# A change to a kernel

A Trainium2 kernel in raw Bass. Each change is traced through the code before it is run; then its result is given, and at the end why.

## The inputs

From the reference program:

~~~python
D_MODEL = 1024
BATCH = 1
SEQ = 1024
DEPTH = 2
DEC_BATCH = 8
DEC_SEQ = 16
PAST_LEN = 2048
CHUNK = 64
N_MIXERS = 2
N_CONV_LAYERS = (DEPTH + 1) // 2
N_HGRN_LAYERS = DEPTH // 2
CONV_K = 31
HG_HEADS = 8
HG_DK = D_MODEL // HG_HEADS
HG_DV = D_MODEL // HG_HEADS
HG_BLOCK = 16
D_FF = 2816
FFN_K = 3
EPS = 1e-6
kernel_name = 'hybrid_conformer_hgrn2_stream_step'
_drawn_inputs = setup_inputs
def setup_inputs(seed: int = 0) -> dict:
    key = jax.random.key(seed)
    ks = iter(jax.random.split(key, 32))
    def nrm(shape, scale):
        return jax.random.normal(next(ks), shape, jnp.float32) * scale
    D, F = D_MODEL, D_FF
    NC, NH = N_CONV_LAYERS, N_HGRN_LAYERS
    return {
        'x_prompt': nrm((BATCH, SEQ, D), 1.0),
        'x_sample': nrm((DEC_BATCH, DEC_SEQ, D), 1.0),
        'cache_conv': nrm((NC, DEC_BATCH, CONV_K - 1, D), 0.5),
        'state_hgrn': nrm((NH, DEC_BATCH, HG_HEADS, HG_DK, HG_DV), 0.5),
        'cache_ffn': nrm((DEPTH, DEC_BATCH, FFN_K - 1, 2 * F), 1.0),
        'norm_mix_w': 1.0 + nrm((DEPTH, D), 0.02),
        'norm_ffn_w': 1.0 + nrm((DEPTH, D), 0.02),
        'norm_final_w': 1.0 + nrm((D,), 0.02),
        'cv_w_pw1': nrm((NC, D, 2 * D), D ** -0.5),
        'cv_b_pw1': nrm((NC, 2 * D), 0.02),
        'cv_w_dw': nrm((NC, CONV_K, D), CONV_K ** -0.5),
        'cv_b_dw': nrm((NC, D), 0.02),
        'cv_ln_g': 1.0 + nrm((NC, D), 0.02),
        'cv_ln_b': nrm((NC, D), 0.02),
        'cv_w_pw2': nrm((NC, D, D), D ** -0.5),
        'cv_b_pw2': nrm((NC, D), 0.02),
        'hg_w_in': nrm((NH, D, 4 * D), D ** -0.5),
        'hg_lb_logits': nrm((NH, D), 0.5),
        'hg_norm_w': 1.0 + nrm((NH, D), 0.02),
        'hg_w_o': nrm((NH, D, D), D ** -0.5),
        'ff_w_up': nrm((DEPTH, D, 2 * F), D ** -0.5),
        'ff_b_up': nrm((DEPTH, 2 * F), 0.02),
        'ff_w_dw': nrm((DEPTH, FFN_K, 2 * F), FFN_K ** -0.5),
        'ff_b_dw': nrm((DEPTH, 2 * F), 0.02),
        'ff_w_down': nrm((DEPTH, F, D), F ** -0.5),
        'ff_b_down': nrm((DEPTH, D), 0.02),
    }
def setup_inputs(seed=0):
    import zlib
    import numpy as np
    out = dict(_drawn_inputs(seed))
    spreads = {}
    factors = {'norm_final_w': 8.2,
     'cv_ln_g': 2.974,
     'cv_ln_b': 3.327,
     'hg_norm_w': 22.359,
     'cv_b_pw2': 2.715,
     'ff_b_dw': 3.55,
     'ff_b_down': 2.781}
    for name, (base, spread) in spreads.items():
        noise = np.random.default_rng([zlib.crc32(name.encode()), seed]).standard_normal(out[name].shape)
        drawn = base * np.exp(spread * noise) if base else spread * noise
        out[name] = __import__('jax').numpy.asarray(drawn.astype(out[name].dtype))
    for name, factor in factors.items():
        out[name] = (out[name] * factor).astype(out[name].dtype)
    return out
~~~

## The kernel

This version passes the check below. Parts that the changes do not touch are left out, as marked.

~~~python
from contextlib import ExitStack
import concourse.bass as bass
from concourse import mybir
ALU = mybir.AluOpType
ACT = mybir.ActivationFunctionType
F32 = mybir.dt.float32
F32R = mybir.dt.float32r
U8 = mybir.dt.uint8
P = 128
D = 1024
SEQ = 1024
NB, NS = 8, 16
T = SEQ + NB * NS
KD = D // P
CONV_K = 31
PE_TAPS = 9
HIST = CONV_K - 1
FF = 2816
FT = FF // P
FGROUPS = FT // 2
HEADS = 8
EPS = 1e-6
NCH = 3
CW = T // NCH
LAST_PROMPT = SEQ - 2 * CW
TCH = T // P
PCH = SEQ // P
FFN_UNITS = 2 * FT + FT
FFN_TAIL = 6 * (FGROUPS - 2) + 5
FFN_STORED = [*range(FFN_TAIL), *(FFN_TAIL + x for x in (2, 3, 4, 0, 1, 5, 6))]
FFN_TILES = 2 * FT + FGROUPS * KD
HG_BIGS = 4 * HEADS
# ... lines 33 to 35 left out
U_HG = U_F0 + FFN_UNITS
U_WO = U_HG + HG_BIGS
U_F1 = U_WO + KD
UNITS = U_F1 + FFN_UNITS
T_PW1 = 0
T_LN = T_PW1 + 3 * KD
T_PW2 = T_LN + 2
T_F0 = T_PW2 + KD
T_HG = T_F0 + FFN_TILES
T_F1 = T_HG + KD
TILES = T_F1 + FFN_TILES
M_N0, M_F0, M_HG = 0, 3, 6
M_F1 = M_HG + 3
M_FIN = M_F1 + 3
P_N0, P_LN, P_F0, P_HG, P_WO, P_F1 = (KD * n for n in range(6))
Q_N0, Q_F0, Q_HG, Q_F1, Q_FIN = (KD * n for n in range(5))
(C_MIX0, C_MIX1, C_FFN0, C_FFN1, C_FIN, C_BA, C_BG, C_BDW, C_LNG, C_LNB, C_BPW2, C_BD0, C_BD1,
 C_LB, C_HGN) = range(15)
NPAR = 15
FW0, FW1, FW2, FBU, FBD = range(5)
LEVELS = 8
STREAM_LEVELS = 5
def pw1_tile(what, c):
    if what == "C":
        return T_PW1 + (3 + 3 * c if c < KD - 1 else 3 * KD - 1)
    return T_PW1 + (("G", "V").index(what) if c == 0 else 3 * c + (-1 if what == "G" else 1))
BIGS = [("F", 0), ("Q", 0), ("V", 0)]
# ... lines 63 to 71 left out
SMALLS = []
for _h in range(HEADS):
    SMALLS += [("VT", _h), ("SUM", _h - 1), ("L0", _h)] if _h else [("L0", _h), ("VT", _h)]
    SMALLS += [("L1", _h)] + ([("RB", _h - 1)] if _h else []) + [(f"L{_l}", _h) for _l in range(2, LEVELS)]
    SMALLS += [(_n, _h) for _n in ("KT", "DS", "NS", "O")]
SMALLS += [("SUM", HEADS - 1), ("RB", HEADS - 1)]
def big_no(what, h):
    return BIGS.index((what, h))
def small_no(what, h):
    return SMALLS.index((what, h))
NARROW = ("SUM", "L5", "L7", "NS")
def small_place(what):
    return 1 if what in NARROW else 0
def small_rank(what, h):
    return len([n for n, _ in SMALLS[:small_no(what, h)] if small_place(n) == small_place(what)])
def raw_count(u):
    twice = len([v for v in range(U_WO, min(u, U_F1 - 1) + 1) if v % 2 == u % 2])
    return 16 * (u // 2 + 1 + twice)
class Count:
    def __init__(self, sem):
        self.sem, self.n, self.i, self.per = sem, 0, 0, 0
    def inc(self, ins):
        self.n += 1
        return ins.then_inc(self.sem, 1)
    def now(self):
        return self.n + self.i * self.per if self.per else self.n
    def enter(self, i, per):
        self.i, self.per, self.start = i, per, self.n
    def leave(self, times):
        assert self.n - self.start == self.per, (self.n - self.start, self.per)
        self.n = self.start + self.per * times
        self.i = self.per = 0
def build(nc, d_w, d_x, d_par, d_taps, d_ffp, d_fhist, d_chist, d_state, d_const, d_mask,
          o_y, o_convp, o_convs, o_hgp, o_hgs, o_ffn):
    with ExitStack() as ctx:
        def sb(name, shape, dt=F32):
            return ctx.enter_context(nc.sbuf_tensor(name, shape, dt))
        def sem(name):
            return ctx.enter_context(nc.semaphore(name))
        X = sb("X", [P, KD, T])
        XH = sb("XH", [P, KD, T], F32R)
        XL = sb("XL", [P, KD, T], F32R)
        WRAW = sb("WRAW", [P, 2, 1024])
        WH = sb("WH", [P, 2, 1024], F32R)
        WL = sb("WL", [P, 2, 1024], F32R)
        RSTD = sb("RSTD", [P, T])
        PAR = sb("PAR", [P, NPAR, KD])
        CONST = sb("CONST", [P, 2 * P + NB])
        IDENT = CONST[:, 0:P]
        ONES = CONST[:, P:2 * P]
        ROWM = CONST[:, 2 * P:2 * P + NB]
        SMALL = sb("SMALL", [P, 2 + 2 * KD + TCH])
        EPSC = SMALL[:, 0:1]
        LB = SMALL[:, 1:1 + KD]
        OMLB = SMALL[:, 1 + KD:1 + 2 * KD]
        R9 = SMALL[:, 1 + 2 * KD:1 + 2 * KD + TCH]
        PAD = SMALL[:, 1 + 2 * KD + TCH:]
        ARENA_F, FFN_F = 13056, 8448
        with nc.sbuf_tensor("HGA", [P, ARENA_F + 4 * T], F32) as HGA:
            pass
        with nc.sbuf_tensor("FFN_ARENA", [P, FFN_F], F32), \
                nc.sbuf_tensor("GH2", [P, 2, T], F32R) as GH2, nc.sbuf_tensor("GL2", [P, 2, T], F32R) as GL2:
            pass
        ARENA = sb("ARENA", [P, ARENA_F])
        GH = sb("GH", [P, 2, T], F32R)
        GL = sb("GL", [P, 2, T], F32R)
        at = [0]
        def cut(*shape, of=None):
            n = 1
            for s in shape:
                n *= s
            of, size = (ARENA, ARENA_F) if of is None else (of, ARENA_F + 4 * T)
            v = of[:, at[0]:at[0] + n]
            at[0] += n
            assert at[0] <= size, at[0]
            if len(shape) == 2:
                v = v.rearrange("p (a b) -> p a b", a=shape[0])
            return v
        GW = HIST + SEQ + NB * (HIST + NS)
        GLU = cut(KD, GW)
        TAPS = cut(CONV_K, KD)
        DIAG = cut(PE_TAPS, P)
        at[0] = 0
        EXT = 2 + SEQ + NB * (2 + NS)
        CE = EXT - 2
        SQ = cut(2, T)
        ACC = cut(T)
        at[0] = 0
        U = cut(2, EXT)
        C = cut(2, EXT)
        GT = cut(T)
        FHIST = cut(2 * FT, 2 * NB)
        UOUT = cut(2 * FT, 2 + 2 * NB)
        FFP = cut(2 * FT, 5)
        NEGB = cut(2 * FT)
        CB = cut(2 * FT)
        assert at[0] <= FFN_F and FFN_F + 4 * T <= ARENA_F, at[0]
        at[0] = 0
        QFS = [cut(T, of=HGA) for _ in range(2)]
        KRS = [cut(T, of=HGA) for _ in range(2)]
        FG = cut(T, of=HGA)
        TOT = cut(T, of=HGA)
        GATE = cut(T, of=HGA)
        VF_FLAT = cut(T, of=HGA)
        VF = VF_FLAT.rearrange("p (c t) -> p c t", c=TCH)
        VT = cut(TCH, P, of=HGA)
        KT = cut(TCH, P, of=HGA)
        SC = cut(TCH, P, of=HGA)
        OSQ = cut(TCH, P, of=HGA)
        SIN = cut(NB, P, of=HGA)
        ST = cut(PCH, P, of=HGA)
        VM = cut(NB, P, of=HGA)
        MASK = cut(LEVELS * P // 4, of=HGA).bitcast(U8).rearrange("p (l c) -> p l c", l=LEVELS)
        XKEPT = nc.dram_tensor("x_kept", [KD, P, T], F32, kind="Internal").ap()
        BANKS = ctx.enter_context(nc.psum_tensor("BANKS", [P, 8, 512], F32))
        PS, MB = BANKS[:, 0:2 * NCH, :], BANKS[:, 2 * NCH:8, :]
        SMALL_AT = (NCH * 512, 2 * NCH * 512)
        FLAT = BANKS.rearrange("p b w -> p (b w)")
        def ps(n):
            return PS[:, (n % 2) * NCH:(n % 2 + 1) * NCH, 0:CW]
        def ps_bank(n, c):
            return PS[:, (n % 2) * NCH + c, 0:CW]
        def pieces(v):
            return v.rearrange("p (c w) -> p c w", c=NCH)
        def big_place(what, h):
            p = 1 if (what, h) == ("Q", 0) else 0
            return PS[:, p * NCH:(p + 1) * NCH, 0:CW]
        def small(what):
            p = small_place(what)
            return FLAT[:, SMALL_AT[p]:SMALL_AT[p] + (SEQ if p else T)]
        def chunk(what, c):
            return small(what)[:, c * P:(c + 1) * P]
        def ps_prompt(n):
            return (PS[:, (n % 2) * NCH:(n % 2) * NCH + 2, 0:CW], ps_bank(n, 2)[:, 0:LAST_PROMPT])
        def ps_streams(n):
            return ps_bank(n, 2)[:, LAST_PROMPT:CW].rearrange("p (b s) -> p b s", b=NB)
        raw_ld = [sem("raw_ld0"), sem("raw_ld1")]
        w_hi = sem("w_hi")
        w_split = sem("w_split")
# ... lines 211 to 213 left out
        mb_free = sem("mb_free")
# ... lines 215 to 221 left out
        mask_in = sem("mask_in")
# ... lines 223 to 238 left out
        yn_rdy = sem("yn_rdy")
        tab_rdy = sem("tab_rdy")
        tap_done = sem("tap_done")
        ca_done = sem("ca_done")
        silu_done = sem("silu_done")
        g_rdy = sem("g_rdy")
        g_hi = sem("g_hi")
        g_lo = sem("g_lo")
        a_full, a_free = sem("a_full"), sem("a_free")
        s_full, s_free = sem("s_full"), [sem("s_free0"), sem("s_free1")]
        kept, o_rdy = sem("kept"), sem("o_rdy")
        f_sig = sem("f_sig")
        gate_silu = sem("gate_silu")
        vm_rdy = sem("vm_rdy")
        kq = sem("kq")
        osq_rdy = sem("osq_rdy")
        dg_rdy = sem("dg_rdy")
        y_rdy = sem("y_rdy")
        def third(k):
            return slice(k * CW, (k + 1) * CW)
        def lin(i, per, c):
            return i * per + c if per else c
        def full(eng, n, i=0, per=0):
            eng.wait_ge(ps_full, lin(i, per, n + 1))
        def emptied(eng, n, i=0, per=0):
            eng.wait_ge(ps_free[n % 2], lin(i, per // 2, n // 2 + 1))
        def full_small(eng, what, h):
            eng.wait_ge(s_full, small_no(what, h) + 1)
        def emptied_small(eng, what, h):
            eng.wait_ge(s_free[small_place(what)], small_rank(what, h) + 1)
        def full_big(eng, what, h):
            eng.wait_ge(a_full, big_no(what, h) + 1)
        def emptied_big(eng, what, h):
            eng.wait_ge(a_free, big_no(what, h) + 1)
        def unit_tile(u):
            def ffn(x, t0):
                if x == 0:
                    return t0
                j, k = divmod(x - 1, 6)
                if x >= FFN_TAIL:
                    t, k = t0 + 1 + 12 * (FGROUPS - 2) + 4, x - FFN_TAIL
                    return t + (k if k < 3 else 3 + 3 + 4 * (k - 3))
                return t0 + 1 + 12 * j + (k if k < 4 else 4 + 3 + 4 * (k - 4))
# ... lines 282 to 293 left out
        def _(sp):
            def load(u, s):
                sp.dma_start(WRAW[:, s, :], d_w[u]).then_inc(raw_ld[s], 16)
# ... lines 297 to 301 left out
            def stretch(first, last):
                with sp.Fori(first // 2, last // 2) as i:
                    for s in range(2):
                        sp.wait_ge(w_split, i * 2 + (s - 1))
                        sp.dma_start(WRAW[:, s, :], d_w[bass.ds(i * 2 + s, 1), :, :].rearrange("a p c -> (a p) c")
                                     ).then_inc(raw_ld[s], 16)
            def ffn_end(u0):
                for x in range(FFN_TAIL - 1, FFN_UNITS):
                    sp.wait_ge(w_split, u0 + x - 1)
                    sp.dma_start(WRAW[:, (u0 + x) % 2, :], d_w[u0 + FFN_STORED[x]]).then_inc(raw_ld[(u0 + x) % 2], 16)
            stretch(2, U_F0 + FFN_TAIL - 1)
            ffn_end(U_F0)
            for a, big in enumerate(BIGS):
                u = U_HG + a
                sp.wait_ge(w_split, u - 1)
                sp.dma_start(WRAW[:, u % 2, :], d_w[STORED[big]]).then_inc(raw_ld[u % 2], 16)
            for m in range(KD):
                u, cols = U_WO + m, slice(m * P, (m + 1) * P)
                sp.wait_ge(w_split, u - 1)
                of_heads = WRAW[:, u % 2, :].rearrange("p (h c) -> p h c", h=HEADS)
                sp.dma_start(of_heads[:, 0:HEADS - 1, :],
                             d_w[W_OF_HEAD0:W_OF_HEAD0 + W_STEP * (HEADS - 2) + 1:W_STEP, :, cols]
                             .rearrange("h p c -> p h c")).then_inc(raw_ld[u % 2], 16)
                sp.dma_start(of_heads[:, HEADS - 1, :], d_w[U_F1 - 1, :, cols]).then_inc(raw_ld[u % 2], 16)
            stretch(U_F1, U_F1 + FFN_TAIL - 1)
            ffn_end(U_F1)
        @block.gpsimd
        def _(pool):
            def split(u, i=0, per=0, used=None):
                s = u % 2
                pool.wait_ge(raw_ld[s], lin(i, 8 * per, raw_count(u)))
                if U_HG <= u - 2 < U_WO:
                    pool.wait_ge(a_full, u - 2 - U_HG + 1)
                elif used is None and u >= 2:
                    used = (unit_tile(u - 2) + 1, 0)
                if used is not None:
                    pool.wait_ge(ps_full, lin(i, used[1], used[0]))
                one = WRAW[:, s, 0:1]
                nc.gpsimd.tensor_tensor(PAD, one, one, ALU.mult)
                nc.gpsimd.tensor_copy(WH[:, s, :], WRAW[:, s, :]).then_inc(w_hi, 1)
                pool.wait_ge(w_hi, lin(i, per, u + 1))
                nc.gpsimd.tensor_tensor(WL[:, s, :], WRAW[:, s, :], WH[:, s, :].bitcast(F32),
                                        ALU.subtract).then_inc(w_split, 1)
            def squares(q0):
                for m in range(KD):
                    square(q0, m)
            def square(q0, m):
                pool.wait_ge(sq_rdy, q0 + m + 1)
                if m == 0:
                    nc.gpsimd.tensor_copy(ACC, SQ[:, 0, :]).then_inc(sq_add, 1)
                else:
                    pool.wait_ge(sq_add, q0 + m)
                    nc.gpsimd.tensor_tensor(ACC, ACC, SQ[:, m % 2, :], ALU.add).then_inc(sq_add, 1)
            def loop(first, times, u, per_u, per_t):
                with pool.Fori(first, times) as i:
                    for k in range(per_u):
                        v = u + k + per_u * first
                        before = unit_tile(v - 2) + 1 - per_t * first
                        assert unit_tile(v - 2 + per_u) + 1 - per_t * (first + 1) == before
                        split(u + k, i, per_u, (before, per_t))
            def ffn(u0):
                for u in range(u0 + 2, u0 + 7):
                    split(u)
                loop(1, FGROUPS - 1, u0 + 1, 6, 12)
                for u in range(u0 + 1 + 6 * (FGROUPS - 1), u0 + FFN_UNITS):
                    split(u)
# ... lines 368 to 374 left out
            split(U_PW2)
            split(U_PW2 + 1)
            for m in range(KD - 1):
                split(U_PW2 + 2 + m)
                square(Q_F0, m)
            square(Q_F0, KD - 1)
            split(U_F0 + 1)
            ffn(U_F0)
            split(U_HG)
            squares(Q_HG)
            split(U_HG + 1)
            for u in range(U_HG + 2, U_F1):
                split(u)
            split(U_F1)
            squares(Q_F1)
            split(U_F1 + 1)
            ffn(U_F1)
            squares(Q_FIN)
        @block.tensor
        def _(pe):
            def free_slot(n, i=0, per=0):
                if per or n >= 2:
                    pe.wait_ge(ps_free[n % 2], lin(i, per // 2, n // 2))
            def product(n, parts, lows=None, hand_over=False, between=None):
# ... lines 399 to 412 left out
            def big(n, u, i=0, per_n=0, per_u=0, lows=None, hand_over=False, between=None):
                pe.wait_ge(w_split, lin(i, per_u, u + 1))
                free_slot(n, i, per_n)
                s = u % 2
                parts = [(WH[:, s, k * P:(k + 1) * P], WL[:, s, k * P:(k + 1) * P],
                          XH[:, k, :], XL[:, k, :]) for k in range(KD)]
                product(n, parts, lows, hand_over, between).then_inc(ps_full, 1)
            def stats(m0, q0):
                pe.wait_ge(sq_add, q0 + KD)
                for c in range(NCH):
                    if m0 + c >= 2:
                        pe.wait_ge(mb_free, m0 + c - 1)
                    nc.tensor.matmul(MB[:, (m0 + c) % 2, 0:CW], ONES, ACC[:, third(c)],
                                     start=True, stop=True).then_inc(mb_full, 1)
            def ffn(t0, u0, m0, q0, p0, g0):
                def down(n, u, j, per_n, per_u, gates, per_g, gh=GH, gl=GL):
                    pe.wait_ge(g_lo, lin(j, per_g, gates))
                    for m in range(KD):
                        v = u + m // 4
                        if m % 4 == 0:
                            pe.wait_ge(w_split, lin(j, per_u, v + 1))
                        free_slot(n + m, j, per_n)
                        a = (m % 4) * 2 * P
                        product(n + m, [(WH[:, v % 2, a + k * P:a + (k + 1) * P],
                                         WL[:, v % 2, a + k * P:a + (k + 1) * P],
                                         gh[:, k, :], gl[:, k, :]) for k in range(2)]).then_inc(ps_full, 1)
                big(t0, u0, lows=p0)
                stats(m0, q0)
                with pe.Fori(0, FGROUPS - 2) as j:
                    for k in range(4):
                        big(t0 + 1 + k, u0 + 1 + k, j, 12, 6)
                    down(t0 + 5, u0 + 5, j, 12, 6, g0 + 2, 2)
                n, u = t0 + 12 * (FGROUPS - 2), u0 + 6 * (FGROUPS - 2)
                for k in range(7):
                    big(n + 1 + k, u + 1 + k)
                down(n + 8, u + 8, 0, 0, 0, g0 + FT - 2, 0)
                down(n + 16, u + 10, 0, 0, 0, g0 + FT, 0, GH2, GL2)
# ... lines 450 to 470 left out
            def convolved(c, i=0, per=0):
                big(pw1_tile("G", c + 1), U_PW1 + 2 * c + 2, i, 3 * per, 2 * per)
                taps(c, i, per)
                big(pw1_tile("V", c + 1), U_PW1 + 2 * c + 3, i, 3 * per, 2 * per)
# ... lines 475 to 496 left out
            def part(what, h, k0, k1, lows=None):
                a = big_no(what, h)
                s = (U_HG + a) % 2
                if k0 == 0:
                    pe.wait_ge(w_split, U_HG + a + 1)
                    if (what, h) == ("F", 0):
                        emptied(pe, T_HG - 2)
                    elif (what, h) == ("Q", 0):
                        emptied(pe, T_HG - 1)
                    elif (what, h) == ("V", 0):
                        emptied_big(pe, "F", 0)
                    else:
                        pe.wait_ge(a_free, a)
                for k in range(k0, k1):
                    if lows is not None:
                        pe.wait_ge(x_lo, lows + k + 1)
                    wh, wl = WH[:, s, k * P:(k + 1) * P], WL[:, s, k * P:(k + 1) * P]
                    for q, (w, x) in enumerate(((wh, XH), (wh, XL), (wl, XH))):
                        for c in range(NCH):
                            ins = nc.tensor.matmul(big_place(what, h)[:, c, :], w, x[:, k, third(c)],
                                                   start=(k == 0 and q == 0), stop=(k == KD - 1 and q == 2),
                                                   skip_group_check=True)
                if k1 == KD:
                    ins.then_inc(a_full, 1)
            def take(what, h):
                n = small_rank(what, h)
                if n:
                    pe.wait_ge(s_free[small_place(what)], n)
                elif small_place(what):
                    pe.wait_ge(mb_free, M_HG + 3)
                else:
                    emptied_big(pe, "Q", 0)
            def scores(l, h):
                if l == 0:
                    emptied_big(pe, "Q", h)
                pe.wait_ge(kq, h * (LEVELS + 1) + l + 1)
                what = f"L{l}"
                take(what, h)
                for c in range(TCH if l < STREAM_LEVELS else PCH):
                    a = slice(c * P, (c + 1) * P)
                    ins = nc.tensor.matmul(chunk(what, c), KRS[h % 2][:, a], QFS[h % 2][:, a], start=True, stop=True)
                ins.then_inc(s_full, 1)
            def values(h):
                emptied_big(pe, "V", h)
                take("VT", h)
                for c in range(TCH):
                    ins = nc.tensor.transpose(chunk("VT", c), VF[:, c, :], IDENT)
                ins.then_inc(s_full, 1)
            def keys(h):
                pe.wait_ge(kq, (h + 1) * (LEVELS + 1))
                take("KT", h)
                for c in range(TCH):
                    ins = nc.tensor.transpose(chunk("KT", c), KRS[h % 2][:, c * P:(c + 1) * P], IDENT)
                ins.then_inc(s_full, 1)
            def stream_states(h):
                emptied_small(pe, "KT", h)
                pe.wait_ge(vm_rdy, h + 1)
                take("NS", h)
                for b in range(0, NB, 4):
                    ins = nc.tensor.matmul(small("NS")[:, b * P:(b + 4) * P], KT[:, PCH, :], VM[:, b:b + 4, :],
                                           start=True, stop=True)
                ins.then_inc(s_full, 1)
            def state_steps(h):
                take("DS", h)
                for c in range(PCH):
                    ins = nc.tensor.matmul(chunk("DS", c), KT[:, c, :], VT[:, c, :], start=True, stop=True)
                ins.then_inc(s_full, 1)
            def outputs(h):
                emptied_small(pe, "DS", h)
                pe.wait_ge(state_in, 16 * (h + 1))
                take("O", h)
                q = QFS[h % 2]
                for c in range(TCH):
                    nc.tensor.matmul(chunk("O", c), VT[:, c, :], SC[:, c, :], start=True, stop=c in (0, PCH))
                    if 0 < c < PCH:
                        nc.tensor.matmul(chunk("O", c), ST[:, c - 1, :], q[:, c * P:(c + 1) * P],
                                         start=False, stop=True)
                for b in range(NB):
                    a = PCH * P + b * NS
                    ins = nc.tensor.matmul(chunk("O", PCH)[:, b * NS:(b + 1) * NS], SIN[:, b, :],
                                           q[:, a:a + NS], start=False, stop=True, skip_group_check=True)
                ins.then_inc(s_full, 1)
            def sums(h):
                pe.wait_ge(osq_rdy, h + 1)
                take("SUM", h)
                for c in range(TCH):
                    ins = nc.tensor.matmul(small("SUM")[:, c:c + 1], OSQ[:, c, :], ONES[:, 0:1], start=True, stop=True)
                ins.then_inc(s_full, 1)
            def spread(h):
                pe.wait_ge(dg_rdy, h + 1)
                take("RB", h)
                for c in range(TCH):
                    ins = nc.tensor.matmul(chunk("RB", c), ONES, OSQ[:, c, :], start=True, stop=True)
                ins.then_inc(s_full, 1)
            part("F", 0, 0, KD, lows=P_HG)
            part("Q", 0, 0, 2)
            stats(M_HG, Q_HG)
            part("Q", 0, 2, KD)
            part("V", 0, 0, KD)
            scores(0, 0)
            part("G", 0, 0, 3)
            values(0)
            part("G", 0, 3, 6)
            scores(1, 0)
            part("G", 0, 6, KD)
            for h in range(HEADS - 2):
                if h:
                    part("G", h, 0, 3)
# ... lines 605 to 665 left out
            scores(0, h)
            part("G", h - 1, 4, 6)
            scores(1, h)
            part("G", h - 1, 6, 7)
            spread(h - 1)
            part("G", h - 1, 7, KD)
            scores(2, h)
            part("G", h, 0, 2)
            scores(3, h)
            part("G", h, 2, 4)
            scores(4, h)
            part("G", h, 4, 5)
            scores(5, h)
            part("G", h, 5, 6)
            scores(6, h)
            part("G", h, 6, 7)
            scores(7, h)
            part("G", h, 7, KD)
            keys(h)
            state_steps(h)
            stream_states(h)
            def projected(m, k0, k1):
                u = U_WO + m
                s = u % 2
                if k0 == 0:
                    pe.wait_ge(w_split, u + 1)
                    if m == 0:
                        emptied_big(pe, "G", HEADS - 1)
                    elif m == 1:
                        emptied_small(pe, "SUM", HEADS - 1)
                        emptied_small(pe, "RB", HEADS - 1)
                    else:
                        free_slot(T_HG + m)
                for k in range(k0, k1):
                    if m == 0:
                        pe.wait_ge(x_lo, P_WO + k + 1)
                    wh, wl = WH[:, s, k * P:(k + 1) * P], WL[:, s, k * P:(k + 1) * P]
                    for q, (w, x) in enumerate(((wh, XH), (wh, XL), (wl, XH))):
                        for c in range(NCH):
                            ins = nc.tensor.matmul(ps_bank(T_HG + m, c), w, x[:, k, third(c)],
                                                   start=(k == 0 and q == 0), stop=(k == KD - 1 and q == 2),
                                                   skip_group_check=True)
                    if m == KD - 1 and k < KD - 1:
                        ins.then_inc(x_used, 1)
                if k1 == KD:
                    ins.then_inc(ps_full, 1)
# ... lines 712 to 726 left out
        def _(act):
            A = nc.scalar.activation
            ac = Count(av)
            def split_x(q0, p0, gain, source, late=None):
                def high(m):
                    A(XH[:, m, :], X[:, m, :], ACT.Identity, scale=PAR[:, gain, m:m + 1]).then_inc(x_hi, 1)
                for m in range(KD):
                    if late is not None and m == KD - 1:
                        for k in range(KD - 1):
                            act.wait_ge(x_used, late + k + 1)
                            high(k)
                    source(m)
                    if p0 is not None and late is None:
                        high(m)
                    if q0 + m >= 2:
                        act.wait_ge(sq_add, q0 + m - 1)
                    A(SQ[:, m % 2, :], X[:, m, :], ACT.Square).then_inc(sq_rdy, 1)
                if late is not None:
                    high(KD - 1)
            def rms(m0):
                for c in range(NCH):
                    act.wait_ge(mb_full, m0 + c + 1)
                    A(RSTD[:, third(c)], MB[:, (m0 + c) % 2, 0:CW], ACT.Sqrt, bias=EPSC, scale=1.0 / D
                      ).then_inc(mb_free, 1)
            act.dma_start(PAR[:], d_par).then_inc(const_in, 16)
            act.dma_start(CONST[:], d_const).then_inc(const_in, 16)
            act.dma_start(TAPS, d_taps).then_inc(hist_in, 16)
            act.wait_ge(const_in, 32)
            for m in range(KD):
                act.wait_ge(x_in[m], 16)
                A(XH[:, m, :], X[:, m, :], ACT.Identity, scale=PAR[:, C_MIX0, m:m + 1]).then_inc(x_hi, 1)
            for m in range(KD):
                if m >= 2:
# ... lines 760 to 766 left out
            def diagonals(c, i=0, per=0):
                if per or c:
                    full(act, pw1_tile("C", c - 1), i, 3 * per)
                for k in range(PE_TAPS):
                    ins = A(DIAG[:, k, :], IDENT, ACT.Identity,
                            scale=TAPS[:, k, bass.ds(lin(i, per, c), 1)])
                ins.then_inc(diag_rdy, 1)
            def sigmoid(c, i=0, per=0):
                emptied(act, pw1_tile("G", c), i, 3 * per)
                cc = bass.ds(lin(i, per, c), 1)
                xc = X[:, cc, :].rearrange("p a t -> p (a t)")
                A(xc, xc, ACT.Sigmoid, bias=PAR[:, C_BG, cc]).then_inc(glu_sig, 1)
            def history(c, i=0, per=0):
                cc = bass.ds(lin(i, per, c), 1)
                act.wait_ge(glu_done, lin(i, per, c + 1))
                act.dma_start(o_convs[cc].rearrange("a p b s -> (a p) b s"),
                              GLU[:, cc, HIST + SEQ:].rearrange("p a (b s) -> p (a b) s", b=NB)
                              [:, :, NS:NS + HIST]).then_inc(cache_out, 16)
# ... lines 785 to 811 left out
            for k in range(KD):
# ... lines 813 to 815 left out
                act.wait_ge(av, ac.now())
                A(XH[:, k, :], X[:, k, :], ACT.Copy).then_inc(x_hi, 1)
            for m in range(KD):
                act.wait_ge(x_lo, P_LN + m + 1)
                act.dma_start(X[:, m, :], d_x[m]).then_inc(x_in[m], 16)
            def x_final(t):
                return lambda m: emptied(act, t - KD + m)
            def ffn(layer, t0, m0, q0, p0, gain, g0, late=None):
                x_final(t0)(0)
                act.dma_start(FHIST, d_fhist[layer]).then_inc(fpar_in, 16)
                act.dma_start(FFP, d_ffp[layer]).then_inc(fpar_in, 16)
                split_x(q0, p0, gain, x_final(t0), late)
                rms(m0)
                act.wait_ge(tab_rdy, layer + 1)
                def tap(n, slot, half, i, per_n, per_s, gates, per_g):
                    emptied(act, n, i, per_n)
                    act.wait_ge(g_rdy, lin(i, per_g, gates)) if per_g or gates else None
                    at = bass.ds(lin(i, per_s, slot), 1) if per_s else slice(slot, slot + 1)
                    A(C[:, half, 0:CE], U[:, half, 2:EXT], ACT.Identity, bias=CB[:, at],
                      scale=FFP[:, at, FW2:FW2 + 1].rearrange("p a b -> p (a b)")).then_inc(tap_done, 1)
                    bias = FFP[:, at, FBU:FBU + 1].rearrange("p a b -> p (a b)")
                    A(UOUT[:, at, 0:2].rearrange("p a b -> p (a b)"), U[:, half, SEQ:SEQ + 2], ACT.Identity, bias=bias)
                    ac.inc(A(UOUT[:, at, 2:].rearrange("p a (b s) -> p (a b) s", b=NB),
                             U[:, half, 2 + SEQ:].rearrange("p (b s) -> p b s", b=NB)[:, :, NS:NS + 2],
                             ACT.Identity, bias=bias))
                def silu(f, i, per):
                    act.wait_ge(ca_done, lin(i, per, f + 1))
                    A(C[:, 0, 0:CE], C[:, 0, 0:CE], ACT.Silu).then_inc(silu_done, 1)
                def high(f, i, per, done, per_t):
                    act.wait_ge(g_rdy, lin(i, per, f + 1))
                    act.wait_ge(ps_full, lin(i, per_t, done))
                    A(GH[:, (f - g0) % 2, :], GT, ACT.Copy).then_inc(g_hi, 1)
                def high_last(f):
                    act.wait_ge(g_rdy, f + 1)
                    A(GH2[:, (f - g0) % 2, :], GT, ACT.Copy).then_inc(g_hi, 1)
                f0 = layer * FT
                tap(t0, 0, 0, 0, 0, 0, g0, 0)
                silu(f0, 0, 0)
                def group(j, last):
                    if last:
                        n, s, g, f = t0 + 12 * (j - 1) + 4, 4 * j, g0 + 2 * j, f0 + 2 * j
                        j, pn, pslot, pf = 0, 0, 0, 0
                    else:
                        n, s, g, f, pn, pslot, pf = t0, 0, g0, f0, 12, 4, 2
                    tap(n + 1, s + 1, 1, j, pn, pslot, g, pf)
                    high_last(g) if last else high(g, j, pf, n + 1, pn)
                    tap(n + 2, s + 2, 0, j, pn, pslot, g + 1, pf)
                    silu(f + 1, j, pf)
                    tap(n + 3, s + 3, 1, j, pn, pslot, g + 1, pf)
                    high_last(g + 1) if last else high(g + 1, j, pf, n + 1, pn)
                    if not last:
                        tap(n + 4, s + 4, 0, j, pn, pslot, g + 2, pf)
                        silu(f + 2, j, pf)
                with act.Fori(0, FGROUPS - 1) as j:
                    ac.enter(j, 4)
                    group(j, False)
                    ac.leave(FGROUPS - 1)
                group(FGROUPS - 1, True)
                act.wait_ge(av, ac.now())
                act.dma_start(o_ffn[layer], UOUT).then_inc(ffn_out, 16)
            ffn(0, T_F0, M_F0, Q_F0, P_F0, C_FFN0, 0, late=0)
            def x_kept(m):
                x_final(T_HG)(m)
                act.dma_start(XKEPT[m], X[:, m, :]).then_inc(kept, 16)
            split_x(Q_HG, P_HG, C_MIX1, x_kept)
            rms(M_HG)
            act.wait_ge(ffn_out, 16)
            act.dma_start(VM, d_mask).then_inc(mask_in, 16)
            def load_state(h):
                act.dma_start(SIN, d_state[h]).then_inc(state_in, 16)
            def flat(v):
                return v.rearrange("p c t -> p (c t)")
            def sigmoid_f(h):
                emptied_big(act, "F", h)
                A(FG, FG, ACT.Sigmoid).then_inc(f_sig, 1)
            def tokens(what, h, dst):
                full_small(act, what, h)
                A(flat(dst), small(what), ACT.Copy).then_inc(s_free[small_place(what)], 1)
            def root(h):
                full_small(act, "SUM", h)
                A(R9, small("SUM")[:, 0:TCH], ACT.Sqrt, bias=EPSC, scale=1.0 / P
                  ).then_inc(s_free[small_place("SUM")], 1)
            def gate_of(h):
                emptied_big(act, "G", h)
                A(GATE, GATE, ACT.Silu).then_inc(gate_silu, 1)
            def states_out(h):
                emptied_small(act, "DS", h)
                act.dma_start(o_hgp[h], ST[:, PCH - 1, :]).then_inc(state_out, 16)
                emptied_small(act, "NS", h)
                act.dma_start(o_hgs[h], VM).then_inc(state_out, 16)
            def output_of(h):
                full_small(act, "O", h)
                A(flat(OSQ), small("O"), ACT.Square).then_inc(osq_rdy, 1)
                if h == 0:
                    act.wait_ge(kept, 16 * KD)
                A(X[:, h, :], small("O"), ACT.Copy).then_inc(s_free[small_place("O")], 1)
            def output_high(k):
                if k == HEADS - 2:
                    act.wait_ge(o_rdy, 1)
                else:
                    emptied_small(act, "RB", k)
                A(XH[:, k, :], X[:, k, :], ACT.Copy).then_inc(x_hi, 1)
            load_state(0)
            sigmoid_f(0)
# ... lines 920 to 955 left out
        def _(dve):
            V = nc.vector
            dc = Count(dv)
            def mine():
                dve.wait_ge(dv, dc.now())
            V.memset(EPSC, EPS).then_inc(eps_rdy, 1)
            dve.wait_ge(const_in, 32)
            V.tensor_tensor(LB, PAR[:, C_LB, :], PAR[:, C_LB, :], ALU.subtract).then_inc(lb_in, 1)
            def low(p0, gain, m):
                dve.wait_ge(x_hi, p0 + m + 1)
                V.scalar_tensor_tensor(out=XL[:, m, :], in0=X[:, m, :], scalar=PAR[:, gain, m:m + 1],
                                       in1=XH[:, m, :].bitcast(F32), op0=ALU.mult, op1=ALU.subtract
                                       ).then_inc(x_lo, 1)
            def rstd(m0):
                for c in range(NCH):
                    dve.wait_ge(mb_free, m0 + c + 1)
                    dc.inc(V.reciprocal(RSTD[:, third(c)], RSTD[:, third(c)]))
                mine()
            def scaled(n, dst, free=True):
                ins = V.tensor_tensor(pieces(dst), ps(n), pieces(RSTD[:]), ALU.mult)
                return ins.then_inc(ps_free[n % 2], 1) if free else ins
            def scaled_apart(n, prompt, streams):
                two, rest = ps_prompt(n)
                V.tensor_tensor(prompt[:, 0:2 * CW].rearrange("p (c w) -> p c w", c=2), two,
                                RSTD[:, 0:2 * CW].rearrange("p (c w) -> p c w", c=2), ALU.mult)
                V.tensor_tensor(prompt[:, 2 * CW:SEQ], rest, RSTD[:, 2 * CW:SEQ], ALU.mult)
                V.tensor_tensor(streams, ps_streams(n), RSTD[:, SEQ:T].rearrange("p (b s) -> p b s", b=NB),
                                ALU.mult).then_inc(ps_free[n % 2], 1)
# ... lines 984 to 995 left out
            def glu_parts(c, i, per):
                cc = bass.ds(lin(i, per, c), 1)
                xc = X[:, cc, :].rearrange("p a t -> p (a t)")
                glu = GLU[:, cc, :].rearrange("p a t -> p (a t)")
                return (cc, xc, xc[:, SEQ:T].rearrange("p (b s) -> p b s", b=NB), glu,
                        glu[:, HIST + SEQ:].rearrange("p (b s) -> p b s", b=NB))
            def gate_in(c, i=0, per=0):
                n = pw1_tile("G", c)
                full(dve, n, i, 3 * per)
                scaled(n, glu_parts(c, i, per)[1])
            def glu_of(c, i=0, per=0):
                cc, xc, x_str, glu, g_str = glu_parts(c, i, per)
                g_new, n = glu[:, HIST:HIST + SEQ], pw1_tile("V", c)
                full(dve, n, i, 3 * per)
                scaled_apart(n, g_new, g_str[:, :, HIST:])
                emptied(dve, n, i, 3 * per)
                dve.wait_ge(glu_sig, lin(i, per, c + 1))
                bias = PAR[:, C_BA, cc]
                V.scalar_tensor_tensor(out=g_new, in0=g_new, scalar=bias, in1=xc[:, 0:SEQ],
                                       op0=ALU.add, op1=ALU.mult)
                V.scalar_tensor_tensor(out=g_str[:, :, HIST:], in0=g_str[:, :, HIST:], scalar=bias,
                                       in1=x_str, op0=ALU.add, op1=ALU.mult).then_inc(glu_done, 1)
# ... lines 1018 to 1067 left out
            def add(n, m, bias=None, i=0, per=0):
                full(dve, n, i, per)
                if bias is None:
                    ins = V.tensor_tensor(pieces(X[:, m, :]), ps(n), pieces(X[:, m, :]), ALU.add)
                else:
                    ins = V.scalar_tensor_tensor(out=pieces(X[:, m, :]), in0=ps(n), scalar=PAR[:, bias, m:m + 1],
                                                 in1=pieces(X[:, m, :]), op0=ALU.add, op1=ALU.add)
                ins.then_inc(ps_free[n % 2], 1)
# ... lines 1076 to 1086 left out
                def col(k):
                    return FFP[:, :, k:k + 1].rearrange("p a b -> p (a b)")
# ... lines 1089 to 1115 left out
                    def tap(k):
                        return V.scalar_tensor_tensor(out=c, in0=u[:, k:k + CE], scalar=FFP[:, at, k:k + 1]
                                                      .rearrange("p a b -> p (a b)"),
                                                      in1=c, op0=ALU.mult, op1=ALU.add)
# ... lines 1120 to 1131 left out
                    def streams(half):
                        return C[:, half, 2 + SEQ:EXT].rearrange("p (b s) -> p b s", b=NB)[:, :, 0:NS]
# ... lines 1134 to 1189 left out
            def blocks(l):
                if l == 0:
                    return FG.rearrange("p (b h) -> p b h", h=2)
                a, w = tot[l]
                return TOT[:, a:a + w].rearrange("p (b h) -> p b h", h=2)
            def projected(what, h, dst):
                full_big(dve, what, h)
                if what == "G":
                    mine()
                V.tensor_tensor(pieces(dst), big_place(what, h), pieces(RSTD[:]), ALU.mult).then_inc(a_free, 1)
            def forget(h):
                dve.wait_ge(f_sig, h + 1)
                dc.inc(V.tensor_scalar(FG, FG, OMLB[:, h:h + 1], LB[:, h:h + 1], ALU.mult, ALU.add))
            def key(h):
                mine()
                V.tensor_scalar(KRS[h % 2], FG, -1.0, 1.0, ALU.mult, ALU.add).then_inc(kq, 1)
            def totals():
                for l in range(1, LEVELS):
                    if l > 1:
                        mine()
                    b = blocks(l - 1)[:, 0:tot[l][1], :]
                    a, w = tot[l]
                    dc.inc(V.tensor_tensor(TOT[:, a:a + w], b[:, :, 0], b[:, :, 1], ALU.mult))
            def pick(l, h):
                what = f"L{l}"
                n = TCH if l < STREAM_LEVELS else PCH
                if l:
                    emptied_small(dve, f"L{l - 1}", h)
                V.copy_predicated(SC[:, 0:n, :], MASK[:, l:l + 1, :].broadcast_to([P, n, P]),
                                  small(what)[:, 0:n * P].rearrange("p (c t) -> p c t", c=n)
                                  ).then_inc(s_free[small_place(what)], 1)
            def own(h):
                full_small(dve, "L0", h)
                emptied_big(dve, "Q", h)
                V.tensor_tensor(QFS[h % 2], QFS[h % 2], FG, ALU.mult).then_inc(kq, 1)
                pick(0, h)
            def decayed(l, h):
# ... lines 1227 to 1239 left out
            def diagonals(h):
                emptied_small(dve, "SUM", h)
                dc.inc(V.reciprocal(R9, R9))
                mine()
                V.tensor_tensor(OSQ, IDENT.rearrange("p (a t) -> p a t", a=1).broadcast_to([P, TCH, P]),
                                R9.rearrange("p (c a) -> p c a", a=1).broadcast_to([P, TCH, P]), ALU.mult
                                ).then_inc(dg_rdy, 1)
            def gated(h):
                emptied_small(dve, "O", h)
                dve.wait_ge(gate_silu, h + 1)
                o = X[:, h, :]
                return V.scalar_tensor_tensor(out=o, in0=o, scalar=PAR[:, C_HGN, h:h + 1], in1=GATE,
                                              op0=ALU.mult, op1=ALU.mult)
            def normed(h):
                full_small(dve, "RB", h)
                o = X[:, h, :]
                mine()
                V.tensor_tensor(o, small("RB"), o, ALU.mult).then_inc(s_free[small_place("RB")], 1)
            def stream_values(h):
                emptied_small(dve, "VT", h)
                if h:
                    dve.wait_ge(state_out, 32 * h)
                V.tensor_tensor(VM, VT[:, PCH:PCH + 1, :].broadcast_to([P, NB, P]),
                                ROWM.rearrange("p (b a) -> p b a", a=1).broadcast_to([P, NB, P]), ALU.mult
                                ).then_inc(vm_rdy, 1)
            def states(h):
                full_small(dve, "DS", h)
                a, w = tot[LEVELS - 1]
                for c in range(PCH):
                    if c == 0:
                        ins = V.tensor_copy(ST[:, 0, :], chunk("DS", 0))
# ... lines 1271 to 1275 left out
                    if c < PCH - 1:
                        dc.inc(ins)
                ins.then_inc(s_free[small_place("DS")], 1)
            def stream_states(h):
                full_small(dve, "NS", h)
                dve.wait_ge(state_in, 16 * (h + 1))
                a, w = tot[STREAM_LEVELS - 1]
                decay = TOT[:, a + w - NB:a + w].rearrange("p (b a) -> p b a", a=1)
                dc.inc(V.tensor_tensor(VM, SIN, decay.broadcast_to([P, NB, P]), ALU.mult))
                mine()
                vm = VM.rearrange("p b v -> p (b v)")
                V.tensor_tensor(vm, vm, small("NS"), ALU.add).then_inc(s_free[small_place("NS")], 1)
            def output_low(k):
                dve.wait_ge(x_hi, P_WO + k + 1)
                V.tensor_tensor(XL[:, k, :], X[:, k, :], XH[:, k, :].bitcast(F32), ALU.subtract
                                ).then_inc(x_lo, 1)
            rstd(M_HG)
            dve.wait_ge(ffn_out, 16)
            projected("F", 0, FG)
            projected("Q", 0, QFS[0])
            dve.wait_ge(mask_in, 16)
            dc.inc(V.memset(SC, 0.0))
            dc.inc(V.tensor_copy(MASK, VM))
            mine()
            forget(0)
            key(0)
            totals()
            projected("V", 0, VF_FLAT)
            for h in range(HEADS):
                if h:
                    totals()
                if 0 < h < HEADS - 1:
                    dc.inc(gated(h - 1))
# ... lines 1309 to 1366 left out
            for m in range(KD):
                V.scalar_tensor_tensor(out=X[:, m, :], in0=X[:, m, :], scalar=PAR[:, C_FIN, m:m + 1],
                                       in1=RSTD[:], op0=ALU.mult, op1=ALU.mult).then_inc(y_rdy, 1)
def kernel(x_prompt, x_sample, cache_conv, state_hgrn, cache_ffn,
           norm_mix_w, norm_ffn_w, norm_final_w,
# ... lines 1372 to 1377 left out
    def tiles(w):
        k, n = w.shape
        return w.reshape(k // P, P, n // P, P).transpose(2, 1, 0, 3)
    def units(w):
        return tiles(w).reshape(-1, P, 1024)
    def channels(v):
        return np.swapaxes(v.reshape(*v.shape[:-1], -1, P), -1, -2)
# ... lines 1385 to 1390 left out
    def ffn_units(layer):
        up = units(arr(ff_w_up)[layer])
        down = tiles(arr(ff_w_down)[layer])
        out = [up[0]]
        for j in range(FGROUPS):
            out += [up[FT + 2 * j], up[2 * j + 1], up[FT + 2 * j + 1]]
            if j < FGROUPS - 1:
                out.append(up[2 * j + 2])
            two = down[:, :, 2 * j:2 * j + 2, :]
            for half in range(2):
                out.append(two[4 * half:4 * half + 4].transpose(1, 0, 2, 3).reshape(P, 1024))
        return out
    stream += ffn_units(0)
    w_in, w_o = units(arr(hg_w_in)[0]), tiles(arr(hg_w_o)[0])
    of = [dict(zip("QFVG", (w_in[k * HEADS + h] for k in range(4))),
               W=w_o[:, :, h, :].transpose(1, 0, 2).reshape(P, 1024)) for h in range(HEADS)]
# ... lines 1407 to 1435 left out
    ins = {"w": np.stack(stream), "x": x, "par": par, "taps": taps, "ffp": ffp, "fhist": fhist, "chist": chist,
           "state": state, "const": const.astype(np.float32), "mask": mask.astype(np.float32)}
    for name, a in ins.items():
        a = np.ascontiguousarray(a)
        arrays["in_" + name] = a
        args.append(nc.dram_tensor("in_" + name, a.shape, mybir.dt.from_np(a.dtype), kind="ExternalInput").ap())
    outs = {"y": [KD, P, T], "convp": [P, KD, HIST], "convs": [KD, P, NB, HIST], "hgp": [HEADS, P, P],
            "hgs": [HEADS, P, NB, P], "ffn": [2, P, 2 * FT, 2 + 2 * NB]}
    for name, shape in outs.items():
        args.append(nc.dram_tensor("out_" + name, shape, F32, kind="ExternalOutput").ap())
# ... lines 1446 to 1457 left out
~~~

## The check

Each version is built for the chip and then run in the instruction-level simulator with its race detector on. The run must end, and the outputs must be finite and agree with the reference within bounds. A version can fail by a data race, a semaphore race, a deadlock, NaN or inf, wrong values, a read of memory that it has not written, or a refusal by the build. The simulator fills memory that was never written with NaN and refuses most reads of bytes that still belong to an earlier tile.

## Change 1, to the kernel above

~~~diff
--- before.py
+++ after.py
@@ -79,9 +79,9 @@
     return BIGS.index((what, h))
 def small_no(what, h):
     return SMALLS.index((what, h))
-NARROW = ("SUM", "L5", "L7", "NS")
+SECOND = ("L0", "RB", "L3", "L5", "L7", "DS", "O")
 def small_place(what):
-    return 1 if what in NARROW else 0
+    return 2 if what == "SUM" else 1 if what in SECOND else 0
 def small_rank(what, h):
     return len([n for n, _ in SMALLS[:small_no(what, h)] if small_place(n) == small_place(what)])
 def raw_count(u):
@@ -185,7 +185,7 @@
         XKEPT = nc.dram_tensor("x_kept", [KD, P, T], F32, kind="Internal").ap()
         BANKS = ctx.enter_context(nc.psum_tensor("BANKS", [P, 8, 512], F32))
         PS, MB = BANKS[:, 0:2 * NCH, :], BANKS[:, 2 * NCH:8, :]
-        SMALL_AT = (NCH * 512, 2 * NCH * 512)
+        SMALL_AT = (NCH * 512, NCH * 512 + T, NCH * 512 + 2 * T)
         FLAT = BANKS.rearrange("p b w -> p (b w)")
         def ps(n):
             return PS[:, (n % 2) * NCH:(n % 2 + 1) * NCH, 0:CW]
@@ -197,8 +197,8 @@
             p = 1 if (what, h) == ("Q", 0) else 0
             return PS[:, p * NCH:(p + 1) * NCH, 0:CW]
         def small(what):
-            p = small_place(what)
-            return FLAT[:, SMALL_AT[p]:SMALL_AT[p] + (SEQ if p else T)]
+            at = SMALL_AT[small_place(what)]
+            return FLAT[:, at:at + {"SUM": TCH, "NS": NB * P}.get(what, T)]
         def chunk(what, c):
             return small(what)[:, c * P:(c + 1) * P]
         def ps_prompt(n):
@@ -245,7 +245,7 @@
         g_hi = sem("g_hi")
         g_lo = sem("g_lo")
         a_full, a_free = sem("a_full"), sem("a_free")
-        s_full, s_free = sem("s_full"), [sem("s_free0"), sem("s_free1")]
+        s_full, s_free = sem("s_full"), [sem(f"s_free{p}") for p in range(3)]
         kept, o_rdy = sem("kept"), sem("o_rdy")
         f_sig = sem("f_sig")
         gate_silu = sem("gate_silu")
@@ -522,9 +522,8 @@
                 n = small_rank(what, h)
                 if n:
                     pe.wait_ge(s_free[small_place(what)], n)
-                elif small_place(what):
+                else:
                     pe.wait_ge(mb_free, M_HG + 3)
-                else:
                     emptied_big(pe, "Q", 0)
             def scores(l, h):
                 if l == 0:
@@ -557,6 +556,7 @@
                                            start=True, stop=True)
                 ins.then_inc(s_full, 1)
             def state_steps(h):
+                emptied_small(pe, "KT", h)
                 take("DS", h)
                 for c in range(PCH):
                     ins = nc.tensor.matmul(chunk("DS", c), KT[:, c, :], VT[:, c, :], start=True, stop=True)
@@ -672,16 +672,17 @@
             scores(2, h)
             part("G", h, 0, 2)
             scores(3, h)
-            part("G", h, 2, 4)
+            part("G", h, 2, 3)
             scores(4, h)
+            part("G", h, 3, 4)
+            scores(5, h)
             part("G", h, 4, 5)
-            scores(5, h)
+            scores(6, h)
             part("G", h, 5, 6)
-            scores(6, h)
+            scores(7, h)
             part("G", h, 6, 7)
-            scores(7, h)
+            keys(h)
             part("G", h, 7, KD)
-            keys(h)
             state_steps(h)
             stream_states(h)
             def projected(m, k0, k1):
@@ -693,6 +694,7 @@
                         emptied_big(pe, "G", HEADS - 1)
                     elif m == 1:
                         emptied_small(pe, "SUM", HEADS - 1)
+                        emptied_small(pe, "NS", HEADS - 1)
                         emptied_small(pe, "RB", HEADS - 1)
                     else:
                         free_slot(T_HG + m)
@@ -893,7 +895,7 @@
                 A(flat(dst), small(what), ACT.Copy).then_inc(s_free[small_place(what)], 1)
             def root(h):
                 full_small(act, "SUM", h)
-                A(R9, small("SUM")[:, 0:TCH], ACT.Sqrt, bias=EPSC, scale=1.0 / P
+                A(R9, small("SUM"), ACT.Sqrt, bias=EPSC, scale=1.0 / P
                   ).then_inc(s_free[small_place("SUM")], 1)
             def gate_of(h):
                 emptied_big(act, "G", h)
~~~

### Trace

1. The diff in order.
 - `NARROW` becomes `SECOND`. L0, RB, L3, L5, L7, DS and O take place 1, SUM takes place 2, and VT, L1, L2, L4, L6, KT and NS take place 0.
 - `SMALL_AT` goes from (1536, 3072) to (1536, 2688, 3840) in fp32 columns of `FLAT`.
 - `small` has width T, except SUM with 9 and NS with 1024.
 - `s_free` becomes three semaphores.
 - `take`: a first use waits for both `mb_free` and Q emptied.
 - `state_steps` gains `emptied_small(pe, "KT", h)`.
 - The last head's order of `part`, `scores` and `keys` is shifted.
 - `projected(1)` also waits for NS.
 - `root` reads `small("SUM")` without a slice.

2. Geometry. A bank is 512 fp32.
 - Place 0 is columns 1536..2687: banks 3 and 4, and bank 5 columns 0..127 (chunk 8).
 - Place 1 is 2688..3839: bank 5 columns 128..511 (chunks 0 to 2), bank 6 (chunks 3 to 6), and bank 7 columns 0..255 (chunks 7 and 8).
 - Place 2 is 3840..3848: bank 7 columns 256..264.
 - `BANKS` ends at 4096, so all fits.
 - No byte is shared, but bank 5 serves places 0 and 1, and bank 7 serves places 1 and 2. Previously place 0 was banks 3 to 5 and place 1 was banks 6 and 7, with no common bank.

3. Does a matmul output cross a bank? Place 1 starts at 21*128, so each 128-wide chunk stays inside one bank. The 512-wide outputs of NS start at 1536 and 2048, whole banks 3 and 4. SUM's columns lie in bank 7. All are legal.

4. Do `start=True` bits harm an open group? `outputs` opens chunk c and closes it before the next chunk. For chunk 8 the eight stream matmuls follow at once on the same queue. Matmuls run in program order on PE, so no other `start` lands between. Closed.

5. First use of the new places. Place 1 overlaps MB (banks 6 and 7) and Q's banks 3 to 5. L0 of head 0 has rank 0 and waits `mb_free` M_HG+3 and Q emptied; VT in place 0 and SUM in place 2 wait the same. Closed by the two waits in `take`.

6. Are the counts of `s_free` sound? For head 0 place 1 releases L0, L3, L5, L7, DS, O in that order; head 1 adds L0, then RB of head 0. Each take waits for all earlier releases in its place, so DVE and ACT increments to one semaphore are separated by a PE wait. `emptied_small` uses the same ranks. SUM alone uses the third, released by ACT. No wait can be met by a different increment.

7. Removed implied waits. `state_steps` reads KT from SBUF; DS formerly took place 0 after KT, and now the added line supplies that wait. For SC, `outputs` needs every pick: DS's take requires L7 released in place 1, and KT's take requires L6 in place 0. `outputs` also waits for DS. Closed.

8. Deadlock? In the last head, `keys(h)` moves before the last k of G. It waits for `kq` and for L6 released, neither of which needs G of that head according to the printed lines. DS, NS and O keep the SMALLS order. `decayed` is partly left out, so its waits cannot be read. Nothing printed closes a cycle.

9. `projected(1)` writes banks 3 to 5. Final users are NS in banks 3 and 4 and RB in bank 5, and both are waited for. KT, the last user of bank 5 from place 0, precedes NS in the same place. Closed.

10. Question: can L1 be written while L0 is read? The first trip, head 0:
 - `own(0)` does `V.tensor_tensor(QFS..., FG).then_inc(kq, 1)`, bringing `kq` to 2, and only then `pick(0, h)`, whose `copy_predicated` reads L0 over banks 5 to 7.
 - PE in `scores(1, 0)` waits `kq >= 2`, which is already met before the pick, then `take("L1", 0)`: place 0 has rank 1 after VT, so it waits only for VT's release by ACT.
 - Then it writes nine chunks; chunk 8 is at 2560..2687, bank 5.
 - Nothing orders that write with the pick's read of chunks 0 to 2 in bank 5. Before the change, L1's take waited for L0's release in the same place.

11. Does a different address rescue it? The Trainium skill's PSUM page states that a TensorE write and a VectorE read in one bank and quadrant collide even at disjoint columns, with no arbitration, and that guarding must be by bank × quadrant. Both accesses span all 128 partitions. The suspicion stands as an unordered bank conflict.

12. Question: SUM against O? `output_of` runs Square of O with `then_inc(osq_rdy, 1)`, then Copy of `small("O")` with the release. `sums(h)` waits only for `osq_rdy` and SUM's own place. So PE writes bank 7 columns 256..264 while ACT's Copy may still read O's chunk 8 at bank 7 columns 128..255. In SMALLS only VT of the next head lies between O and SUM, and its take waits for NS in place 0, not for O. For the last head, O is followed directly by SUM. A second unordered pair in one bank, repeated for each head; formerly O was in banks 3 to 5 and SUM in bank 6.

13. A middle trip, head 3. L4 in place 0 takes after L2, so its chunk 8 in bank 5 can meet the pick of L3 in bank 5 if `decayed` signals `kq` before that pick; that part is left out. DS is guarded against KT by the added wait, and NS uses only banks 3 and 4, so those two are clean.

14. `root`'s unsliced read is nine columns, the same as before, into `R9` of nine. Legal for ScalarE, and written by `sums`.

15. Weighing. Counts, widths, data dependencies and accumulation hold. The packing at 2688 and 3840 makes separately released places share banks 5 and 7, and steps 10 and 12 leave PE writes unordered with DVE and ACT reads there. The values in disjoint columns would remain right if only bytes were compared. The L1 against L0 case comes first, in head 0. The forecast is a PSUM bank conflict reported as a data race; the remaining doubt is whether the detector works by bank.

Verdict before the run: it fails with a data race (chance of passing: 24 in 100).

### Result

The version failed with a data race.

~~~text
PsumBankConflict: PSUM bank conflict (core 0): PE WRITE(BANKS) and the earlier DVE READ(BANKS) both use PSUM bank 5, partitions 0-31, and nothing orders them: the earlier instruction is DVE instruction #972 and engine PE is only synchronized with DVE instructions through #970.
Prior Instruction I-13391 : DVE CopyPredicated out=[dt.float32@HGA_set+11520:[[17664, 128], [1, 1152]]] in=[dt.uint8@HGA_set+67584:[[70656, 128], [0, 9], [1, 128]], dt.float32@BANKS_set+2688:[[4096, 128], [1, 1152]]]  update:S[s_free1]++1
Current Instruction I-4609 :  PE Matmult out=[dt.float32@BANKS_set+2560:[[4096, 128], [1, 128]]] in=[dt.float32@CONST_set:[[264, 128], [1, 128]], dt.float32@HGA_set+9088:[[17664, 128], [1, 128]]] start_tensor_calc=True stop_tensor_calc=True is_transpose=True tile_size=(128, 128) tile_position=(0, 0)  update:S[s_full]++1
~~~

## Why change 1 failed

Another version passed the same check. Against the failing version (the hunks that bear on the fault; 12 others are left out):

~~~diff
--- before.py
+++ after.py
@@ -79,9 +79,9 @@
     return BIGS.index((what, h))
 def small_no(what, h):
     return SMALLS.index((what, h))
-SECOND = ("L0", "RB", "L3", "L5", "L7", "DS", "O")
+NARROW = ("SUM", "L5", "L7", "NS")
 def small_place(what):
-    return 2 if what == "SUM" else 1 if what in SECOND else 0
+    return 1 if what in NARROW else 0
 def small_rank(what, h):
     return len([n for n, _ in SMALLS[:small_no(what, h)] if small_place(n) == small_place(what)])
 def raw_count(u):
@@ -185,7 +185,7 @@
         XKEPT = nc.dram_tensor("x_kept", [KD, P, T], F32, kind="Internal").ap()
         BANKS = ctx.enter_context(nc.psum_tensor("BANKS", [P, 8, 512], F32))
         PS, MB = BANKS[:, 0:2 * NCH, :], BANKS[:, 2 * NCH:8, :]
-        SMALL_AT = (NCH * 512, NCH * 512 + T, NCH * 512 + 2 * T)
+        SMALL_AT = (NCH * 512, 2 * NCH * 512)
         FLAT = BANKS.rearrange("p b w -> p (b w)")
         def ps(n):
             return PS[:, (n % 2) * NCH:(n % 2 + 1) * NCH, 0:CW]
~~~

Place 1 begins at column 2688, in bank 5 (columns 2560 to 3071), and chunk 8 of place 0 is 2560 to 2687, in the same bank. `SECOND` puts L0 in place 1 and leaves VT in place 0, so each has its own `s_free`.

In head 0, `pick(0, h)` reads L0 from 2688, 1152 columns wide. PE goes on to `values(0)`, which waits for `emptied_big(pe, "V", h)` and, at rank 0, only for `mb_free` and Q. None follows the pick. Its transpose of chunk 8 reads `HGA_set+9088`, which is VF at 8064 + 1024, and writes 2560. The mask byte 67584 is 16896 × 4, level 0, so the prior read is L0's. PE is synchronized through #970; the pick is #972.

The repair's `NARROW` returns L0 to place 0 beside VT, where VT has rank 1 and waits for `s_free0` ≥ 1, the pick's own release. With `SMALL_AT` at 1536 and 3072, the places share no bank. That cures it.

The rule is in the message and in the Trainium skill's PSUM page: TensorE writing and VectorE reading one bank × quadrant collide even at disjoint columns, and colliding reads return wrong data. A run on the chip could go wrong when the two overlap in time.

The trace in hindsight. Steps 10 and 11 decided it: bank 5 shared by separately released places, and the skill's rule. The colliding writer was misnamed.

Step 5: "the same. Closed by the two waits in `take`" is false for VT; neither wait follows L0's pick. It is false for SUM too, by the trace's own step 12: neither wait follows the Copy of O. It also says place 1 overlaps "Q's banks 3 to 5"; of these it touches bank 5 alone.

Step 15: "The L1 against L0 case comes first" is false; `values(0)` precedes `scores(1, 0)` and met the pick first.

The result settles that the detector works by bank. L1 against L0, and step 12's SUM against O, were not run; the passing version has neither, since L0 and L1 share a place and O and SUM lie in different banks. Steps 8 and 13 touched the left-out `decayed`.

To carry over. When PSUM regions with separate release semaphores are repacked, compute the banks of each region's first and last chunk, and where two regions share a bank, check every access in one, first uses included, against another engine's unordered accesses in the other, reads against reads included.
